# A change to a kernel

A Trainium2 kernel in Tile. Each change is traced through the code before it is run; then its result is given, and at the end why.

## The inputs

From the reference program:

~~~python
D_MODEL = 1024
BATCH = 1
SEQ = 256
DEPTH = 2
GRID_W = 64
CTX_LEN = 256
HEAD_DIM = 64
N_EVEN = (DEPTH + 1) // 2
N_ODD = DEPTH // 2
ROPE_THETA = 10000.0
EPS = 1e-6
ATTN_SCALE = HEAD_DIM ** -0.5
A_HEADS = 8
A_KV_HEADS = 2
A_WINDOW = 128
A_BLOCK = 128
B_HEADS = 8
B_WIN_H = 8
B_WIN_W = 16
C_HEADS = 8
C_KV_HEADS = 2
C_BLOCK = 128
D_CH = 512
HY_ORDER = 2
HY_SHORT = 3
HY_BANDS = 16
HY_EMB = 1 + 2 * HY_BANDS
HY_FFN = 64
HY_MAX_DECAY = math.log(1e-2) / 0.3
HY_MIN_DECAY = math.log(1e-2) / 1.5
A_Q = A_HEADS * HEAD_DIM
A_KV = A_KV_HEADS * HEAD_DIM
B_W = B_HEADS * HEAD_DIM
C_Q = C_HEADS * HEAD_DIM
C_KV = C_KV_HEADS * HEAD_DIM
EVEN_SPLIT = (A_Q, A_KV, A_KV, B_W, B_W, B_W)
ODD_SPLIT = (C_Q, C_KV, C_KV, 3 * D_CH)
EVEN_IN = A_Q + 2 * A_KV + 3 * B_W
ODD_IN = C_Q + 2 * C_KV + 3 * D_CH
EVEN_OUT = A_Q + B_W
ODD_OUT = C_Q + D_CH
N_EXPERTS = 16
N_GROUPS = 4
EXPERTS_PER_GROUP = N_EXPERTS // N_GROUPS
TOP_K = 2
D_EXPERT = 512
F32 = jnp.float32
~~~

The reference program's inputs, by name, type and shape:

~~~text
x: float32 [1, 256, 1024]
c: float32 [1, 1024]
ctx: float32 [1, 256, 1024]
c_ctx: float32 [1024]
w_ada: float32 [2, 1024, 6144]
b_ada: float32 [2, 6144]
norm_g: float32 [2, 2, 1024]
final_g: float32 [1024]
w_in_even: float32 [1, 1024, 2304]
w_out_even: float32 [1, 1024, 1024]
a_sink: float32 [1, 8]
b_rpb: float32 [1, 8, 15, 31]
w_in_odd: float32 [1, 1024, 2304]
w_out_odd: float32 [1, 1024, 1024]
c_qnorm: float32 [1, 64]
c_knorm: float32 [1, 64]
hy_short_w: float32 [1, 3, 1536]
hy_short_b: float32 [1, 1536]
hy_w1: float32 [1, 33, 64]
hy_b1: float32 [1, 64]
hy_f1: float32 [1, 64]
hy_w2: float32 [1, 64, 64]
hy_b2: float32 [1, 64]
hy_f2: float32 [1, 64]
hy_w3: float32 [1, 64, 2048]
hy_b3: float32 [1, 2048]
hy_bias: float32 [1, 2, 512]
w_router: float32 [1024, 16]
b_router: float32 [16]
moe_wg: float32 [2, 16, 1024, 512]
moe_wu: float32 [2, 16, 1024, 512]
moe_wd: float32 [2, 16, 512, 1024]
~~~

## The kernel

This version passes the check below. Parts that the changes do not touch are left out, as marked.

~~~python
import math
from contextlib import ExitStack
from itertools import chain
import numpy as np
import concourse.bass as bass
import concourse.tile as tile
from concourse import mybir
from concourse.bass import ds
from concourse.masks import make_identity
from concourse._compat import with_exitstack
F32 = mybir.dt.float32
F32R = mybir.dt.float32r
BF = mybir.dt.bfloat16
# ... lines 14 to 20 left out
P = 128
D = 1024
KD = 8
EPS = 1e-6
NEG = -1e30
NE = 16
RING, EXTRA = 7, 5
SLOTS = (96, 96)
# ... lines 29 to 33 left out
def _layout(parts):
    at, off = {}, 0
    for name, n in parts:
        at[name] = (off, n)
        off += n
    return at, off
CONST_AT, CONST_N = _layout([
    ("cos", 256), ("sin", 256), ("tri", 256), ("colm", 64), ("upper", 128),
    ("iota", 128), ("tok", 8), ("base", 16), ("rev", 16),
# ... lines 43 to 51 left out
def const_arrays():
# ... lines 53 to 79 left out
    put("iota", np.tile(q, (P, 1)))
# ... lines 81 to 113 left out
def prep(inp):
# ... lines 115 to 119 left out
    out["rows"] = np.concatenate([
# ... lines 121 to 135 left out
    aq = we[:, :512].reshape(D, 2, 4, 64).transpose(0, 2, 1, 3).reshape(D, 512)
# ... lines 137 to 139 left out
    ao = wo[:512].reshape(2, 4, 64, D).transpose(1, 0, 2, 3).reshape(512, D)
# ... lines 141 to 145 left out
    cq = wi[:, :512].reshape(D, 2, 4, 64).transpose(0, 2, 1, 3).reshape(D, 512)
    out["w_in_o"] = np.concatenate([wi[:, 768:1792], wi[:, 512:768], cq, wi[:, 1792:]], 1)
    wo = g["w_out_odd"][0]
    co = wo[:512].reshape(2, 4, 64, D).transpose(1, 0, 2, 3).reshape(512, D)
# ... lines 150 to 155 left out
    out["final_g"] = g["final_g"].reshape(1, D)
# ... lines 157 to 159 left out
    return {k: np.ascontiguousarray(v) for k, v in out.items()}
_INS = ["xin", "rows", "adab", "w_ada", "w_in_e", "w_out_e", "sinkb", "rpb", "w_in_o", "w_out_o", "hyw",
        "w_router", "final_g", "moe_wg", "moe_wu", "moe_wd", "consts", "hyc"]
class Stream:
    def __init__(self, nc, main, specs):
        self.nc, self.specs = nc, specs
        self.pools = {"main": main, "extra": None}
        self.held = {"main": [], "extra": []}
# ... lines 168 to 174 stand in the diff
            if self.pools[key] is None:
                return
            pool, bufs = self.pools[key]
            h = self.held[key]
# ... lines 179 to 185 stand in the diff
        self.ahead()
        t = self.tiles[self.used]
        self.used += 1
        return t
@with_exitstack
def tile_hybrid_flow(ctx, tc, xin, rows, adab, w_ada, w_in_e, w_out_e, sinkb, rpb, w_in_o, w_out_o, hyw,
                     w_router, final_g, moe_wg, moe_wu, moe_wd, consts, hyc, out, dbg=None, cap=128):
    nc = tc.nc
    V, S, G, T, SY = nc.vector, nc.scalar, nc.gpsimd, nc.tensor, nc.sync
    dbg = dbg or {}
    keep = ctx.enter_context(tc.tile_pool(name="keep", bufs=1))
    ring = ctx.enter_context(tc.tile_pool(name="ring", bufs=RING))
# ... lines 198 to 200 left out
    dram = ctx.enter_context(tc.tile_pool(name="dram", bufs=1, space=DRAM))
    def phase(kind):
# ... lines 203 to 206 left out
        bank["bufs"] = dict(acc=2, s=3, tp=2, y=1) if kind[0] == "p" else dict(acc=4, s=0, tp=2, y=2)
    def btile(shape, tag, name):
        return bank["pool"].tile(shape, F32, tag=tag, name=name, bufs=bank["bufs"][tag])
    def acc(name):
        return btile([P, 512], "acc", name)
    def stile(name):
        return btile([P, 512], "s", name)
    def tpt(name):
        return btile([P, 4, P], "tp", name)
# ... lines 216 to 218 left out
    mrow = dram.tile([2, 6, 2, D], F32, name="mrow")
    h2d = [dram.tile([512, D], F32, name="h2d0"), dram.tile([256, D], F32, name="h2d1")]
    caps = [min(cap, n) for n in SLOTS]
    over_tiles = [-(-(TT - c) // P) for TT, c in zip((512, 256), caps)]
    ybuf = [dram.tile([NE * n + 1, D], F32, name=f"ybuf{l}") for l, n in enumerate(SLOTS)]
    yover = [dram.tile([NE * n * P + 1, D], F32, name=f"yover{l}") for l, n in enumerate(over_tiles)]
    kspec = dram.tile([2, 2, 256, 512], F32, name="kspec")
    rows_sb = keep.tile([ROW_N, P], F32, name="rows_sb")
    SY.dma_start(rows_sb, rows)
    xr = keep.tile([P, 4, D], F32, name="xr")
    xv = xin.rearrange("(i p) d -> p i d", p=P)
    cst = keep.tile([P, CONST_N], F32, name="cst")
    def cc(name):
        o, n = CONST_AT[name]
        return cst[:, o : o + n]
    ident = keep.tile([P, P], F32, name="ident")
    make_identity(nc, ident)
# ... lines 236 to 241 left out
    wr = keep.tile([P, KD, NE], F32, name="wr")
# ... lines 243 to 254 left out
    def wtiles(ap, c0, c1, moe=False):
# ... lines 256 to 259 left out
        for k in range(0, v.shape[1], per):
            key = "main"
            if moe:
                key = "main" if nm[0] % (RING + EXTRA) < RING else "extra"
                nm[0] += 1
            r.append((v[:, k : k + per], [P, per, n], key))
        return r
    def ada_specs(l, parts, halves=(0, 1)):
        return sum([wtiles(w_ada[l], q * D + h * 512, q * D + h * 512 + 512) for q in parts for h in halves], [])
    def moe_specs(l):
        r = []
        for e in range(NE + 1):
            if e < NE:
                r += wtiles(moe_wg[l, e], 0, DE, True)
            if e:
                r += wtiles(moe_wd[l, e - 1], 0, D, True)
            if e < NE:
# ... lines 277 to 289 left out
    until_moe0 = len(specs)
# ... lines 291 to 295 left out
    W = Stream(nc, (ring, RING), specs)
    def first():
        ps0 = tpt("ps0")
        T.transpose(ps0[:, 0, 0:ROW_N], rows_sb, ident[:ROW_N, :ROW_N])
# ... lines 300 to 305 left out
    def ada_bias(l, part, pool):
        t = pool.tile([P, 4, P], F32, name=f"ab{l}_{part}", tag="ab", bufs=2)
        G.dma_start(t[:, 0:2], adab[l, part])
        if part in (1, 4):
            G.dma_start(t[:, 2:4], adab[l, 6 + part // 4])
        return t
    def g_ada(l, part, pool, cols=None, vs=(), halves=(0, 1), bias=None):
        t = bias if bias is not None else ada_bias(l, part, pool)
        for half in halves:
            ps = stile(f"ada{l}_{part}_{half}")
            for k in range(KD):
                if k % 4 == 0:
                    w = W.get()
# ... lines 319 to 325 left out
            if part in (1, 4):
                V.scalar_tensor_tensor(dst, dst, 1.0, t[:, 2 + half], op0=ALU.add, op1=ALU.mult)
            if cols is not None:
                yield
            if cols is not None:
                pt = tpt(f"adat{l}_{part}_{half}")
                T.transpose(pt[:, 0], dst, ident)
# ... lines 333 to 342 left out
        for _ in g:
# ... lines 344 to 350 left out
        for _ in side:
# ... lines 352 to 366 left out
        S.activation(rs, ss, AF.Sqrt, bias=epsc, scale=1.0 / D)
# ... lines 368 to 376 left out
        T.matmul(o, al, bh, start=first, stop=False)
        T.matmul(o, ah, bl, start=False, stop=False)
        T.matmul(o, ah, bh, start=False, stop=last)
# ... lines 380 to 400 left out
    class Splits:
        def __init__(self, tiles, n, lead=2, pool_lo=True):
# ... lines 403 to 415 left out
        def fill(self):
            while len(self.queue) <= self.lead:
                g = next(self.src, None)
                if g is None:
                    break
                self.queue.append(g)
# ... lines 422 to 424 left out
    def split_tiles(n, count):
        sp = Splits((W.get() for _ in range(count)), n, 0)
        for _ in range(4 * count):
# ... lines 428 to 478 left out
    def rope(dst, src, pool, nm, n=1):
# ... lines 480 to 487 left out
        G.tensor_tensor(dst, v3(t1), v3(sh), op=ALU.add)
    def g_attend(pool, chunks):
# ... lines 490 to 515 left out
        def weights(u):
# ... lines 517 to 531 left out
            for h in range(2):
                for j in range(n):
                    at = slice(j * w, j * w + w)
# ... lines 535 to 539 left out
        def scale(u):
# ... lines 541 to 546 left out
            for h in range(2):
                for j in range(n):
                    at = slice(j * w, j * w + w)
                    V.tensor_scalar_mul(pr[:, h, at], pr[:, h, at], ls[:, h, j : j + 1])
        def turn(u):
# ... lines 552 to 555 left out
            at = slice(u["qi"] * P, u["qi"] * P + P)
            for h in range(2):
                tp = tpt(f"tp{h}")
# ... lines 559 to 592 left out
    def g_out(l, pool, oh, ol, gate, tiles, ws, k0, lead=2):
        sp = ws if isinstance(ws, Splits) else Splits(ws, 512, lead, pool_lo=False)
# ... lines 595 to 609 left out
    def g_h2(l, i, ti, a, pool, g2, sh2, lg, parts=None):
        h2 = pool.tile([P, D], F32, name=f"h2_{l}_{i}", tag="h2", bufs=4 if l == 0 else 2)
        ss = small.tile([P, 1], F32, name=f"ssm{l}_{i}", tag="ss", bufs=4)
        S.activation(h2, xr[:, ti], AF.Square, accum_out=ss)
        rs = small.tile([P, 1], F32, name=f"rsm{l}_{i}", tag="rs", bufs=4)
        S.activation(rs, ss, AF.Sqrt, bias=epsc, scale=1.0 / D)
        yield
        V.reciprocal(rs, rs)
        V.scalar_tensor_tensor(h2, xr[:, ti], rs, g2[:, a], op0=ALU.mult, op1=ALU.mult)
        G.tensor_add(h2, h2, sh2[:, a])
        S.dma_start(h2d[l][i * P : (i + 1) * P, :], h2)
        yield
        hT = pool.tile([P, KD, P], F32, name=f"h2T_{l}_{i}", tag="h2T", bufs=2)
        for q in range(2):
            tp = tpt(f"h2p{l}_{i}_{q}")
            for k in range(4):
                T.transpose(tp[:, k], h2[:, (q * 4 + k) * P : (q * 4 + k + 1) * P], ident)
            S.activation(hT[:, 4 * q : 4 * q + 4], tp, AF.Copy)
        yield
        for k in range(KD):
            T.matmul(lg[:, i * NE : (i + 1) * NE], hT[:, k], wr[:, k], start=(k == 0), stop=(k == KD - 1))
        if parts:
            rest = pool.tile([P, D], F32, name=f"h2r{l}_{i}", tag="h2r")
            S.activation(parts[:, 0, i], h2, AF.Copy)
            V.tensor_sub(rest, h2, parts[:, 0, i])
            S.activation(parts[:, 1, i], rest, AF.Copy)
            G.tensor_sub(parts[:, 2, i], rest, parts[:, 1, i])
        yield
    def gather(l, dst, idx):
        G.indirect_dma_start(out=dst, out_offset=None, in_=h2d[l], in_offset=bass.IndirectOffsetOnAxis(ap=idx, axis=0),
                             bounds_check=h2d[l].shape[0] - 1, oob_is_err=False)
    def g_route(l, pool, lg, r):
        NT = 4 if l == 0 else 2
        TT = NT * P
        C = caps[l]
        n16 = NT * NE
# ... lines 646 to 648 left out
        def kt(name, shape=None, dt=F32, bufs=1):
            return pool.tile(shape or [P, n16], dt, name=f"{name}{l}", tag=name, bufs=bufs)
        rt = kt
# ... lines 652 to 654 left out
        V.tensor_add(i3(sel), i3(s), sb_bc[:, 8:24].unsqueeze(1).to_broadcast([P, NT, NE]))
        revb = cc("rev")[:, 0:4].unsqueeze(1).to_broadcast([P, NT * 4, 4])
        def first_max(val, mname, ohname):
# ... lines 658 to 660 left out
            V.tensor_tensor(v4(oh), v4(val), bc4(m), op=ALU.is_equal)
            V.tensor_tensor(v4(oh), v4(oh), revb, op=ALU.mult)
            r = rt("rmax", [P, NT * 4])
            V.reduce_max(r, v4(oh), axis=AX.X)
            V.tensor_tensor(v4(oh), v4(oh), bc4(r), op=ALU.is_equal)
            return m, oh
        m1, oh1 = first_max(sel, "m1", "oh1")
        sel2 = rt("sel2")
        V.scalar_tensor_tensor(sel2, oh1, NEG, sel, op0=ALU.mult, op1=ALU.add)
        m2, oh2 = first_max(sel2, "m2", "oh2")
        gs = rt("gs", [P, NT * 4])
        V.tensor_add(gs, m1, m2)
# ... lines 673 to 675 left out
        V.reduce_max(gm, g3(gs), axis=AX.X)
        go = rt("go", [P, NT * 4])
        V.tensor_tensor(g3(go), g3(gs), gb(gm), op=ALU.is_equal)
        V.tensor_tensor(g3(go), g3(go), cc("rev")[:, 0:4].unsqueeze(1).to_broadcast([P, NT, 4]), op=ALU.mult)
        V.reduce_max(gm, g3(go), axis=AX.X)
        V.tensor_tensor(g3(go), g3(go), gb(gm), op=ALU.is_equal)
        A = rt("A")
        V.tensor_add(A, oh1, oh2)
        V.tensor_tensor(v4(A), v4(A), bc4(go), op=ALU.mult)
# ... lines 685 to 687 left out
        pp = tpt(f"pos{l}")
        for i in range(NT):
            o = pp[:, 0, i * NE : (i + 1) * NE]
            for j in range(i):
                T.matmul(o, ones_b, Ab[:, j * NE : (j + 1) * NE], start=(j == 0), stop=False)
            T.matmul(o, upper_b, Ab[:, i * NE : (i + 1) * NE], start=(i == 0), stop=True)
        for i in range(NT):
            T.matmul(pp[:, 1, 0:NE], ones_b, Ab[:, i * NE : (i + 1) * NE], start=(i == 0), stop=(i == NT - 1))
        pos = rt("pos", [P, n16 + NE])
        posm = kt("posm")
        V.scalar_tensor_tensor(posm, pp[:, 0, 0:n16], 1.0, A, op0=ALU.add, op1=ALU.mult)
        V.tensor_scalar_add(posm, posm, -1.0)
        S.activation(pos[:, 0:n16], pp[:, 0, 0:n16], AF.Copy)
        S.activation(pos[:, n16:], pp[:, 1, 0:NE], AF.Copy)
# ... lines 702 to 704 left out
        V.reduce_sum(den, i3(comb), axis=AX.X)
        V.reciprocal(den, den)
        V.tensor_tensor(i3(comb), i3(comb), den.unsqueeze(2).to_broadcast([P, NT, NE]), op=ALU.mult)
        tab = kt("tab", [P, NT, NE, 6], BF)
        tb3 = tok_b.rearrange("p (i a) -> p i a", a=2)[:, 0:NT]
        for a in range(2):
            G.tensor_copy(tab[:, :, :, a], tb3[:, :, a : a + 1].to_broadcast([P, NT, NE]))
        G.tensor_copy(tab[:, :, :, 2:3], cc("one").unsqueeze(1).unsqueeze(2).to_broadcast([P, NT, NE, 1]))
        cb = kt("cb", dt=BF)
# ... lines 714 to 718 left out
        def one_hot(hp, pos_of, off, i, bufs):
            hot = hp.tile([P, P], BF, name=f"hot{l}", tag="hot", bufs=bufs)
            if off:
                hf = hp.tile([P, P], F32, name=f"hotf{l}", tag="hotf", bufs=1)
                V.tensor_scalar(hf, cc("iota"), float(off), pos_of(i), op0=ALU.add, op1=ALU.is_equal)
                V.tensor_copy(hot, hf)
            else:
                V.tensor_scalar(hot, cc("iota"), pos_of(i), None, op0=ALU.is_equal)
            return hot
        ids = kt("ids", [P, NE], I32)
        csl = kt("csl", [P, NE])
        def unpack(src, n, idst, cdst, hp):
            f = hp.tile([P, NE], F32, name=f"idf{l}", tag="idf", bufs=1)[:, 0:n]
            V.tensor_scalar(f, src[:, :, 2], -4096.0, 4096.0, op0=ALU.mult, op1=ALU.add)
            V.tensor_add(f, f, src[:, :, 0])
            V.tensor_add(f, f, src[:, :, 1])
            V.tensor_copy(idst, f)
            V.tensor_copy(f, src[:, :, 5])
            V.tensor_add(f, f, src[:, :, 4])
            V.tensor_add(cdst, f, src[:, :, 3])
        def group(es):
            idp = tpt(f"ids{l}_{es[0]}")
            for e in es:
                for i in range(NT):
                    hot = one_hot(pool, lambda i: posm[:, i * NE + e : i * NE + e + 1], 0, i, 4)
                    o = 6 * (e - es[0])
                    T.matmul(idp[:, 0, o : o + 6], hot, tab[:, i, e], start=(i == 0), stop=(i == NT - 1))
            n = len(es)
            at = slice(es[0], es[0] + n)
            unpack(idp[:, 0, 0 : 6 * n].rearrange("p (e a) -> p e a", a=6), n, ids[:, at], csl[:, at], pool)
        def rest():
            eb = kt("eb", [P, 2, NT])
            pq = kt("pq", [P, 2, NT])
            tmp = rt("rtmp")
            for a, oh in enumerate((oh1, oh2)):
                V.tensor_tensor(v4(oh), v4(oh), bc4(go), op=ALU.mult)
                V.tensor_mul(tmp, pos[:, 0:n16], oh)
                V.reduce_sum(pq[:, a], i3(tmp), axis=AX.X)
                V.tensor_tensor(i3(tmp), i3(oh), cc("base").unsqueeze(1).to_broadcast([P, NT, NE]), op=ALU.mult)
                V.reduce_sum(eb[:, a], i3(tmp), axis=AX.X)
            inm = kt("inm", [P, 2, NT])
# ... lines 760 to 769 stand in the diff
            V.tensor_copy(cmi, cmx)
            r.update(eb=eb, pq=pq, inm=inm, ri=ri, rowi=rowi, cmi=cmi)
        yield
        if l == 0:
# ... lines 774 to 794 stand in the diff
        C, N = caps[l], SLOTS[l]
        yb, yv = ybuf[l], yover[l]
        i3 = lambda t: t.rearrange("p (i e) -> p i e", i=NT)
        posm, tab, ids, csl, one_hot = (r[n] for n in ("posm", "tab", "ids", "csl", "one_hot"))
        lctx = tc.tile_pool(name=f"ml{l}", bufs=1, reuse_waits="tile")
        lp = lctx.__enter__()
        if l == 0:
            gts = [lp.tile([P, D], F32, name=f"gt{l}_{b}", tag=f"gt{b}") for b in range(2)]
            for t in gts:
                G.memset(t, 0.0)
            gather(l, gts[0][0:N], ids[0:N, 0:1])
        def halves(e):
            return [lp.tile([P, KD, N], F32R, name=f"{t}{l}_{e}", tag=t, bufs=2) for t in ("th", "tl")]
        def tokens(e):
            gt = gts[e % 2]
            if e + 1 < NE:
                gather(l, gts[(e + 1) % 2][0:N], ids[0:N, e + 1 : e + 2])
            yield
            th, tl = halves(e)
            new.append((th, tl))
            for q in range(2):
                if q:
                    yield
                tp = tpt(f"gp{l}_{e}_{q}")
                for k in range(4):
                    T.transpose(tp[:, k, 0:N], gt[0:N, (q * 4 + k) * P : (q * 4 + k + 1) * P], ident[0:N, 0:N])
                S.activation(th[:, q * 4 : q * 4 + 4], tp[:, :, 0:N], AF.Copy)
                V.tensor_sub(tl[:, q * 4 : q * 4 + 4], tp[:, :, 0:N], th[:, q * 4 : q * 4 + 4].bitcast(F32))
        def tokens_pe(e):
            hot = [one_hot(lp, lambda i: posm[:, i * NE + e : i * NE + e + 1], 0, i, 4) for i in range(NT)]
            idp = tpt(f"ids{l}_{e}")
            for i in range(NT):
                T.matmul(idp[:, 0, 0:6], hot[i], tab[:, i, e], start=(i == 0), stop=(i == NT - 1))
            V.reduce_sum(csl[:, e : e + 1], idp[:, 0, 3:6], axis=AX.X)
            yield
            th, tl = halves(e)
            new.append((th, tl))
            for q in range(2):
                if q:
                    yield
                tp = tpt(f"gp{l}_{e}_{q}")
                for k in range(4):
                    at = slice((q * 4 + k) * P, (q * 4 + k + 1) * P)
                    for j in range(3):
                        for i in range(NT):
                            T.matmul(tp[:, k, 0:N], parts[:, j, i, at], hot[i][:, 0:N], start=(j == 0 and i == 0), stop=(j == 2 and i == NT - 1))
                S.activation(th[:, q * 4 : q * 4 + 4], tp[:, :, 0:N], AF.Copy)
                V.tensor_sub(tl[:, q * 4 : q * 4 + 4], tp[:, :, 0:N], th[:, q * 4 : q * 4 + 4].bitcast(F32))
        def widen(th, tl, o, ahead=None, at=()):
            for k, hi, lo in split_tiles(512, 2):
                mm3(o[0:N], th[:, k], tl[:, k], hi, lo, k == 0, k == KD - 1)
                if ahead and k in at:
                    next(ahead, None)
        def inner(e, gu, out):
            he = lp.tile([P, DE], F32, name=f"he{l}_{e}", tag="he", bufs=1)
            S.activation(he[0:N], gu[0][0:N], AF.Silu)
            V.tensor_mul(he[0:N], he[0:N], gu[1][0:N])
            yield
# ... lines 853 to 860 stand in the diff
            yield
        def down(e, hh, hl, ahead, at):
            yp = [ypt(f"y{l}_{e}_{b}") for b in range(2)]
            for n, hi, lo in split_tiles(D, 2):
                k, b = n // 2, n % 2
# ... lines 866 to 881 stand in the diff
        run(take(0))
        prev = None
        for e in range(NE + 1):
            if l == 0 and e in (0, 3, 7, 11):
                r["group"](list(range(2, 6) if e == 0 else range(e + 3, min(e + 7, NE))))
            hid = []
            hidden = inner(e - 1, prev, hid) if e else iter(())
            ahead = take(e + 1) if e + 1 < NE else iter(())
            if e < NE:
                cur = new.pop()
# ... lines 892 to 903 stand in the diff
        W.ahead()
        over = nc.values_load(cmi[0:1, 0:1], min_val=0, max_val=TT)
        n_over = over_tiles[l]
        with tc.If(over > C):
            if l == 0:
                gt, ft = gts
            else:
                spare = m1.tile([P, 3, D], F32, name="spare", tag="h2parts")
                gt, ft = spare[:, 0], spare[:, 1]
            G.memset(gt, 0.0)
            with tc.For_i(0, NE, 1) as e:
                pe = lp.tile([P, NT, 1], F32, name=f"fpe{l}", tag="fpe", bufs=1)
                V.tensor_copy(pe, i3(posm)[:, :, ds(e, 1)])
                tab_e = lp.tile([P, NT, 6], tab.dtype, name=f"ftab{l}", tag="ftab", bufs=1)
                V.tensor_copy(tab_e.unsqueeze(2), tab[:, :, ds(e, 1), :])
                for sl in range(n_over):
                    fid = tpt(f"fid{l}_{sl}")
                    for i in range(NT):
                        hot = one_hot(lp, lambda i: pe[:, i], C + sl * P, i, 4)
                        T.matmul(fid[:, 0, 0:6], hot, tab_e[:, i], start=(i == 0), stop=(i == NT - 1))
                    fi = lp.tile([P, 1], I32, name=f"ffi{l}", tag="ffi", bufs=1)
                    fc = lp.tile([P, 1], F32, name=f"ffc{l}", tag="ffc", bufs=1)
                    r["unpack"](fid[:, 0, 0:6].rearrange("p (e a) -> p e a", a=6), 1, fi, fc, lp)
                    gather(l, gt, fi[:, :1])
                    th = ft.rearrange("p (k t) -> p k t", k=KD)
                    for q in range(2):
                        tp = tpt(f"fgp{l}_{q}")
                        for k in range(4):
                            T.transpose(tp[:, k], gt[:, (q * 4 + k) * P : (q * 4 + k + 1) * P], ident)
                        S.activation(th[:, q * 4 : q * 4 + 4], tp, AF.Copy)
                    gu = [acc(f"fgu{l}_{a}") for a in range(2)]
                    for a, ww in enumerate((moe_wg, moe_wu)):
                        for k in range(KD):
                            w = wsp.tile([P, DE], F32, name=f"fw{l}", tag="whi")
                            SY.dma_start(w, ww[l, ds(e, 1), k * P : (k + 1) * P, :].rearrange("a p n -> (a p) n"))
                            T.matmul(gu[a], th[:, k], w, start=(k == 0), stop=(k == KD - 1))
                    he = lp.tile([P, DE], F32, name=f"fhe{l}", tag="he", bufs=1)
                    S.activation(he, gu[0], AF.Silu)
                    V.tensor_mul(he, he, gu[1])
# ... lines 943 to 949 stand in the diff
                    for b in range(2):
                        for k in range(4):
                            w = wsp.tile([P, DE], F32, name=f"fwd{l}", tag="whi")
                            SY.dma_start(w, moe_wd[l, ds(e, 1), k * P : (k + 1) * P, b * 512 : b * 512 + 512].rearrange("a p n -> (a p) n"))
                            T.matmul(yp[b], hT[:, k], w, start=(k == 0), stop=(k == 3))
                        at = slice(b * 512, b * 512 + 512)
                        if l == 0:
                            V.tensor_scalar_mul(yo[:, at], yp[b], fc)
                        else:
                            V.scalar_tensor_tensor(yo[:, at], yp[b], fc, gate5[:, 0, at], op0=ALU.mult, op1=ALU.mult)
                    SY.dma_start(yv[ds(e * (n_over * P) + sl * P, P), :], yo)
            V.tensor_scalar(inm, inm, -1.0, 1.0, op0=ALU.mult, op1=ALU.add)
            V.tensor_scalar_add(pq, pq, -float(C) - NE * n_over * P)
            V.scalar_tensor_tensor(ri, eb, float(n_over * P), pq, op0=ALU.mult, op1=ALU.add)
            V.tensor_mul(ri, ri, inm)
# ... lines 965 to 971 stand in the diff
            SY.dma_start(dbg[name], t)
    def g_filters(pool, hc, hw):
        def hk(name):
            o, n = HY_AT[name]
            return hc[:, o - 1024 : o - 1024 + n]
        def sin_layer(dst, ps, f, b, nm):
            a = pool.tile([64, 256], F32, name="sa" + nm, tag="sa", bufs=1)
            q = pool.tile([64, 256], F32, name="sq" + nm, tag="sqq", bufs=1)
            V.tensor_scalar(a, ps, rcol(b)[0:64], rcol(f)[0:64], op0=ALU.add, op1=ALU.mult)
            V.tensor_scalar(q, a, 1.0 / (2 * math.pi), MAGIC, op0=ALU.mult, op1=ALU.add)
            V.tensor_scalar_add(q, q, -MAGIC)
            for c in TWO_PI:
                V.scalar_tensor_tensor(a, q, -c, a, op0=ALU.mult, op1=ALU.add)
# ... lines 985 to 1001 left out
        for o in range(2):
            fil, abt = [], []
            for i in range(2):
                ps = [(acc if i == 0 else stile)(f"hyf{o}{i}{d}") for d in range(2)]
# ... lines 1006 to 1014 left out
                fil.append(f)
                abt += ab
                if i:
                    for ab in abt[:3]:
                        G.tensor_add(abt[3], abt[3], ab)
                yield
            fils.append(fil)
            abts.append(abt)
        for o in range(2):
            fil = fils[o]
            G.memset(fil[0][1][0:1], 0.0)
# ... lines 1026 to 1032 left out
        for o in range(2):
            fil = fils[o]
            for ci, mat in enumerate(("fc", "fs")):
                m = hk(mat).rearrange("p (i f) -> p i f", i=2)
                for ft in range(2):
# ... lines 1038 to 1040 left out
                    kt = pool.tile([P, 512], F32, name=f"hykt{o}{ci}{ft}", tag="fk", bufs=2)
                    S.activation(kt, ps, AF.Copy)
                    G.dma_start(kspec[o, ci, ft * P : ft * P + P, :], kt)
                    yield
            nrm = tpt(f"hynorm{o}")
# ... lines 1046 to 1048 left out
            V.tensor_scalar(hn, nrm[:, 0, 0:4], EPS, 256.0, op0=ALU.add, op1=ALU.mult)
# ... lines 1050 to 1056 left out
    hh = ph.tile([P, KD, 512], F32R, name="hh0")
    hl = ph.tile([P, KD, 512], F32R, name="hl0")
    with tc.tile_pool(name="l0n", bufs=1, reuse_waits="tile") as pa:
        hw = pa.tile([65, 64 + 64 + 2048], F32, name="hyw_sb")
        hc = pa.tile([P, HY_N - 1024], F32, name="hyk")
        SY.dma_start(hw[:, 0:128], hyw[:, 0:128])
        SY.dma_start(hc[0:33, 0:256], hyc[0:33, 1024:1280])
        W.limit = 2
        W.ahead()
        SY.dma_start(hw[:, 128:], hyw[:, 128:])
        SY.dma_start(hc[:, 256:], hyc[:, 1280:])
        W.limit = 4
        W.ahead()
        for i in range(4):
            SY.dma_start(xr[:, i], xv[:, i])
        W.limit = RING
        W.ahead()
        SY.dma_start(cst, consts)
        SY.dma_start(wr, w_router.rearrange("(k p) e -> p k e", p=P))
        W.limit = len(specs)
        bias = {part: ada_bias(0, part, pa) for part in (1, 0)}
        first()
        def ada_half(part, half):
            run(g_ada(0, part, pa, cols=1 - part, halves=(half,), bias=bias[part]))
        filters = g_filters(pa, hc, hw)
        fill = lambda n=1: [next(filters, None) for _ in range(n)]
        fill(2)
        ada_half(1, 0)
        fill(3)
        S.activation(warm, epsc, AF.Sqrt)
        ada_half(0, 0)
        xn = [norm_row(0, i, pa) for i in range(4)]
        fill(2)
        for th in range(2):
            norm_cols(0, pa, xn, hh, hl, 0, th)
        fill()
        norm_cols(0, pa, xn, hh, hl, 1, 0)
        fill()
        norm_cols(0, pa, xn, hh, hl, 1, 1)
        fill()
        ada_half(1, 1)
        fill()
        ada_half(0, 1)
        fill()
        for kp in range(2, 4):
            for th in range(2):
                norm_cols(0, pa, xn, hh, hl, kp, th)
                fill()
        run(filters)
        V.tensor_copy(upper_b, cc("upper"))
        V.tensor_copy(tok_b, cc("tok"))
        V.tensor_copy(tri_b, cc("tri"))
        V.tensor_copy(ident_b, ident)
# ... lines 1110 to 1113 left out
    with tc.tile_pool(name="l0q", bufs=1, reuse_waits="tile") as pq:
# ... lines 1115 to 1123 left out
        def ev_rope(tile_of, nm):
            def f(c, ps):
                d = tile_of(c)
                S.activation(d[:, 0:256], ps[:, 0:256], AF.Copy)
                rope(d[:, 256:512].unsqueeze(1), ps[:, 256:512], pq, nm)
            return f
        def ev_copy(tile_of):
            def f(c, ps):
                S.activation(tile_of(c), ps, AF.Copy)
# ... lines 1133 to 1140 left out
        sp = Splits((W.get() for _ in range(9)), 256, pool_lo=False)
        for j in range(2):
            run(g_fm(sp, hh, hl, 0, ev_rope(lambda c: q_tile(2 * j + c), "q"), f"qa{j}"))
        run(g_kv(sp, hh, hl, ev_rope(lambda c: k_tile("a"), "k"), vA, "kva"))
        dense = []
        for j in range(2):
            dense += [g_fm(sp, hh, hl, 0, ev_copy(lambda c, j=j: q_tile(4 + 2 * j + c)), f"qb{j}"),
                      g_fm(sp, hh, hl, 0, ev_copy(lambda c, j=j: k_tile(2 * j + c)), f"kb{j}"),
                      g_tok(sp, hh, hl, vB[:, :, 256 * j : 256 * j + 256], f"vb{j}")]
# ... lines 1150 to 1157 left out
        def bias_load(c):
            E = tabs[c] = pe.tile([P, 2, 6, 64], F32, name=f"E{c}", tag="E", bufs=2)
            for rp in range(2):
                for h in range(2):
                    src = bass.AP(tensor=rpb.tensor, offset=rpb.offset + (2 * c + h) * 7 * 128 + (1 - rp) * 128 + 63,
                                  ap=[[wrow - 1, 64], [128, 6], [1, 64]])
                    G.dma_start(E[64 * rp : 64 * rp + 64, h], src)
        def bias_tab(c):
            Ef = tabs[c].rearrange("p h m k -> p (h m) k")
            V.scalar_tensor_tensor(Ef, Ef, 8.0, cc("colm").unsqueeze(1).to_broadcast([P, 12, 64]), op0=ALU.mult, op1=ALU.add)
# ... lines 1168 to 1170 left out
        def chunk_b(c):
            oh[4 + c], ol[4 + c] = htiles(pb, f"o{c}", 1, 512, f"oh{c}_") + htiles(pb, f"p{c}", 1, 512, f"ol{c}_")
            def bias(h, qt, ps):
                m0_ = 2 - 2 * (qt - 2)
                T.matmul(ps[:, 256:512], ident, tabs[c][:, h, m0_ : m0_ + 4, :].rearrange("p m k -> p (m k)"), start=False, stop=True)
            return dict(nm=f"B{c}", q=qs[4 + c], k=ks[c], v=lambda kc, h: vB[:, kc, 128 * c + 64 * h : 128 * c + 64 * h + 64],
                        oh=oh[4 + c], ol=ol[4 + c], bias=bias, sink=None, qtiles=(0, 1, 2, 3), prep=lambda: bias_tab(c))
        def ada_row(l, part):
            at = {1: 0, 0: 1}.get(part)
            return g_ada(l, part, pe, cols=at, vs=() if at is not None else ((0, 1) if l == 0 else (1,)))
        gate = {}
        def first_out():
            yield from g_out(0, pb, oh, ol, gate[0], [(i, i, i // 2) for i in range(4)], (W.get() for _ in range(2)), 0)
        second = Splits((W.get() for _ in range(2)), 512, pool_lo=False)
        def ahead_out():
            second.fill()
# ... lines 1187 to 1190 left out
        fill = chain(ada_row(0, 2), gate_rows(), ada_row(0, 4), ada_row(0, 3), first_out(),
                     ada_row(0, 5), ada_row(1, 1), ada_row(1, 0), ahead_out())
        weave(g_attend(pq, [chunk_b(c) for c in range(4)]), fill, 1.3)
# ... lines 1194 to 1198 left out
    oactx.__exit__(None, None, None)
    pectx.__exit__(None, None, None)
    m0ctx = tc.tile_pool(name="m0", bufs=1, reuse_waits="tile")
    m0 = m0ctx.__enter__()
    route0 = {}
    with tc.tile_pool(name="mp0", bufs=1, reuse_waits="tile") as pp_:
        g2 = bcast(0, 4, pp_, (0, 1))
        sh2 = bcast(0, 3, pp_, (0, 1))
# ... lines 1207 to 1213 stand in the diff
        hs = [g_h2(0, i, i, i // 2, pp_, g2, sh2, lg) for i in range(4)]
        for _ in range(5):
            next(ob)
        S.activation(warm, epsc, AF.Sqrt)
        for i in range(4):
            next(ob, None)
            next(hs[i])
            if i:
# ... lines 1222 to 1226 left out
            if i < 3:
                next(hs[i + 1])
            next(hs[i])
    pbctx.__exit__(None, None, None)
    g5ctx = tc.tile_pool(name="g50", bufs=1, side="right", reuse_waits="tile")
    gate5 = bcast(0, 5, g5ctx.__enter__(), (0, 1))
    exctx = tc.tile_pool(name="extra0", bufs=EXTRA, side="right", reuse_waits="tile")
    W.extra((exctx.__enter__(), EXTRA))
# ... lines 1235 to 1241 stand in the diff
    exctx.__exit__(None, None, None)
    m0ctx.__exit__(None, None, None)
    phase("p1")
    hxctx = tc.tile_pool(name="l1h", bufs=1, reuse_waits="tile")
    ph = hxctx.__enter__()
    hh = ph.tile([P, KD, 512], F32R, name="hh1")
    hl = ph.tile([P, KD, 512], F32R, name="hl1")
    uctx = tc.tile_pool(name="l1u", bufs=1, reuse_waits="tile")
    uc = uctx.__enter__().tile([P, 12, 256], F32, name="uc")
    def ev_u(c0):
        def f(c, ps):
            cu = c0 + c
            w = lambda j: rcol("sw")[:, j * 12 + cu : j * 12 + cu + 1]
            S.activation(uc[:, cu], ps, AF.Identity, bias=rcol("sb")[:, cu : cu + 1], scale=w(1))
            V.scalar_tensor_tensor(uc[:, cu, 1:256], ps[:, 0:255], w(0), uc[:, cu, 1:256], op0=ALU.mult, op1=ALU.add)
            V.scalar_tensor_tensor(uc[:, cu, 0:255], ps[:, 1:256], w(2), uc[:, cu, 0:255], op0=ALU.mult, op1=ALU.add)
        return f
    order = tc.manual_schedule()
    order.__enter__()
    sp = Splits((W.get() for _ in range(9)), 256, pool_lo=False)
    with tc.tile_pool(name="l1n", bufs=1, side="right", reuse_waits="tile") as pa:
# ... lines 1263 to 1275 stand in the diff
        W.ahead()
        for i in (2, 3):
            xn[i] = norm_row(1, i, pa)
        for kp in range(4):
            norm_cols(1, pa, xn, hh, hl, kp, 1)
        def context():
            for i in (0, 1):
                combine(0, gate5, i, ys[i])
                yield
            for i in (0, 1):
                xn[i] = norm_row(1, i, pa)
                yield
            for kp in range(4):
                norm_cols(1, pa, xn, hh, hl, kp, 0)
                yield
        dense = chain(*[g_fm(sp, hh, hl, 256, ev_u(2 * j), f"uv{j}") for j in range(2)])
# ... lines 1292 to 1294 left out
    dump("x2", xr)
# ... lines 1296 to 1305 left out
    G.dma_start(hc, hyc[:, 0:1024])
    def g_qk(raw, gain, last, nm):
# ... lines 1308 to 1310 left out
        ms = tpt("ms" + nm)
        for i in range(4):
            T.matmul(ms[:, 0, 2 * i : 2 * i + 2], sq[:, i * P : i * P + P], cc("blk")[:, 0:P:64], start=True, stop=True)
# ... lines 1314 to 1318 left out
        G.tensor_copy(wide, rs.rearrange("p (i h) -> p i h", i=4).unsqueeze(3).to_broadcast([P, 4, 2, 64]))
        yield
        sc = tpt("sc" + nm)
        for i in range(4):
            T.matmul(sc[:, i], wide[:, i].rearrange("p h f -> p (h f)"), ident, start=True, stop=True)
        yield
        V.scalar_tensor_tensor(raw, raw, gain, sc.rearrange("p a b -> p (a b)"), op0=ALU.mult, op1=ALU.mult)
        last(raw)
        yield
    def ev_k(c, ps):
        raw = po.tile([P, 512], F32, name="rawk", tag="scr", bufs=2)
        S.activation(raw, ps, AF.Copy)
        def last(nn):
            S.activation(kC[:, 0:256], nn[:, 0:256], AF.Copy)
            rope(kC[:, 256:512].unsqueeze(1), nn[:, 256:512], pool, "k1")
        later.append(g_qk(raw, rcol("kn"), last, "k"))
    def ev_q(c0):
        got = []
        def f(c, ps):
            if c == 0:
                got.append(po.tile([P, 512], F32, name=f"rawq{c0}", tag="scr", bufs=2))
            S.activation(got[0][:, c * 256 : c * 256 + 256], ps, AF.Copy)
            if c == 1:
                later.append(g_qk(got[0], rcol("qn"), lambda nn: rope(qC[:, c0 : c0 + 2], nn, pool, "q1", 2), f"q{c0}"))
# ... lines 1343 to 1346 left out
    def hy_load(o):
        K = [[None] * 2, [None] * 2]
        for ci in range(2):
            for ft in range(2):
                K[ci][ft] = pool.tile([P, 512], F32, name=f"K{o}{ci}{ft}", tag="K", bufs=4)
                G.dma_start(K[ci][ft], kspec[o, ci, ft * P : ft * P + P, :])
        return K
    def g_hyf(o, K):
        zq = pool.tile([P, 2, 4, 256], F32, name=f"zt{o}", tag="pt").rearrange("p a b c -> p (a b c)")
        zt = [zq[:, i * 512 : i * 512 + 512] for i in range(2)]
        for i in range(2):
            tp = tpt(f"zp{o}{i}")
            for c in range(4):
                T.transpose(tp[:, c], uc[:, c, i * P : i * P + P], ident)
            S.activation(zt[i], tp.rearrange("p a b -> p (a b)"), AF.Copy)
        yield
        for ft in range(2):
            zs = [stile(f"Z{o}{ft}{ci}") for ci in range(2)]
            for ci, mat in enumerate(("dc", "ds")):
# ... lines 1366 to 1371 left out
            for ci in range(2):
                V.tensor_mul(K[ci][ft], zs[0], K[ci][ft])
                (G.tensor_add if ci else G.tensor_sub)(K[ci][ft], K[ci][ft], t[ci])
            yield
    def g_hyb(o, Y):
        for c in range(4):
            yp = tpt(f"yc{o}{c}").rearrange("p a b -> p (a b)")
            n = 0
            for ci, mat in enumerate(("dc", "ds")):
                for ft in range(2):
                    T.matmul(yp[:, 0:256], Y[ci][ft][:, c * P : c * P + P], hk(mat)[:, ft], start=(n == 0), stop=(n == 3))
                    n += 1
            j = o * 4 + c
            S.activation(uc[:, c], uc[:, c], AF.Copy, scale=rcol("hb")[:, j : j + 1])
            V.scalar_tensor_tensor(uc[:, c], yp[:, 0:256], hyn[:, j : j + 1], uc[:, c], op0=ALU.mult, op1=ALU.add)
            V.tensor_mul(uc[:, c], uc[:, c], uc[:, 4 * (o + 1) + c])
            if o == 1:
                S.activation(oh[4 + c], uc[:, c], AF.Copy)
                V.tensor_sub(ol[4 + c], uc[:, c], oh[4 + c].bitcast(F32))
            yield
    def chunk_c(c):
        return dict(nm=f"C{c}", q=qC[:, c], k=kC, v=lambda kc, h: vt1[:, kc, 64 * h : 64 * h + 64], oh=oh[c], ol=ol[c], bias=None,
                    sink=None, qtiles=(2, 3))
    K0 = hy_load(0)
    weave(g_hyf(0, K0), chain(*[g_fm(sp, hh, hl, 256, ev_u(4 + 2 * j), f"ug{j}") for j in range(2)]), 1.5)
# ... lines 1397 to 1402 left out
    weave(tail_side(), chain(g_kv(sp, hh, hl, ev_k, vt1, "kvc"), *[g_fm(sp, hh, hl, 256, ev_q(2 * j), f"qc{j}") for j in range(2)]), 1.0)
    class Part:
        def tile(self, shape, dt, name, tag, bufs):
            return po.tile(shape, dt, name=name, tag="scr", bufs=2)
    def second_half():
        yield from chain(*[g_fm(sp, hh, hl, 256, ev_u(8 + 2 * j), f"uh{j}") for j in range(2)])
        yield from g_ada(1, 2, Part(), vs=(1,))
# ... lines 1410 to 1424 left out
    m1ctx = tc.tile_pool(name="m1", bufs=1, reuse_waits="tile")
    m1 = m1ctx.__enter__()
# ... lines 1427 to 1429 left out
    fg = pb.tile([P, D], F32, name="fg")
    G.dma_start(fg, final_g[0].partition_broadcast(P))
# ... lines 1432 to 1434 left out
    ob = [g_out(1, pg, oh, ol, gate2, [(i, 2 + i, 0) for i in range(2)], (W.get() for _ in range(2)), k0) for k0 in (0, 4)]
# ... lines 1436 to 1438 left out
    route1 = {}
    parts = m1.tile([P, 3, 2, D], BF, name="h2parts", tag="h2parts")
    lg = ypt("lg1")
    hs = [g_h2(1, i, 2 + i, 0, pg, g2, sh2, lg, parts) for i in range(2)]
    for _ in range(3):
# ... lines 1444 to 1449 left out
    for _ in range(3):
        for i in range(2):
            next(hs[i])
    gate5 = bcast(1, 5, pb, (1,))
    run(g_route(1, m1, lg, route1))
    pgctx.__exit__(None, None, None)
    order.__exit__(None, None, None)
    l1ctx.__exit__(None, None, None)
    exctx = tc.tile_pool(name="extra1", bufs=EXTRA, side="right", reuse_waits="tile")
    W.extra((exctx.__enter__(), EXTRA))
    W.ahead()
    dump("x3", xr)
# ... lines 1462 to 1470 stand in the diff
            SY.dma_start(out[i * P : (i + 1) * P, :], xr[:, 2 + i])
    m1ctx.__exit__(None, None, None)
    pbctx.__exit__(None, None, None)
    exctx.__exit__(None, None, None)
    bank["ctx"].__exit__(None, None, None)
def _two_pi():
    c1 = np.float32(6.28125)
    c2 = np.float32(2 * math.pi - float(c1))
    c3 = np.float32(2 * math.pi - float(c1) - float(c2))
    return [float(c1), float(c2), float(c3)]
TWO_PI = _two_pi()
_OUTS = [((256, 1024), 'float32')]
def kernel(**inputs):
# ... lines 1484 to 1489 left out
    for name in _INS:
        a = host[name]
        arrays[f"in_{name}_dram"] = a
        args.append(nc.dram_tensor(f"in_{name}_dram", a.shape, mybir.dt.from_np(a.dtype), kind="ExternalInput").ap())
    for i, (shape, dtype) in enumerate(_OUTS):
        dt = mybir.dt.from_np(np.dtype(dtype))
        args.append(nc.dram_tensor(f"out_{i}_dram", shape, dt, kind="ExternalOutput").ap())
# ... lines 1497 to 1500 left out
~~~

## The check

Each version is built for the chip and then run in the instruction-level simulator with its race detector on. The run must end, and the outputs must be finite and agree with the reference within bounds. A version can fail by a data race, a semaphore race, a deadlock, NaN or inf, wrong values, a read of memory that it has not written, or a refusal by the build. The simulator fills memory that was never written with NaN and refuses most reads of bytes that still belong to an earlier tile. Tile gives a tile its slot at its first write; tiles of one tag take their slots in the order in which the code first writes them, while other ready work may be reordered; a deadlock over slots is found when the kernel is built.

## Change 1, to the kernel above

~~~diff
--- before.py
+++ after.py
@@ -168,7 +168,7 @@
         self.tiles, self.used, self.limit = [], 0, len(specs)
     def extra(self, pool):
         self.pools["extra"], self.held["extra"] = pool, []
-    def ahead(self):
+    def ahead(self, eng=None):
         while len(self.tiles) < self.limit:
             j = len(self.tiles)
             src, shape, key = self.specs[j]
@@ -179,7 +179,7 @@
             if len(h) >= bufs and h[-bufs] >= self.used:
                 return
             t = pool.tile(shape, F32, name="wt", tag="wt")
-            self.nc.sync.dma_start(t, src)
+            (eng or self.nc.sync).dma_start(t, src)
             self.tiles.append(t)
             h.append(j)
     def get(self):
@@ -760,10 +760,15 @@
             V.tensor_scalar(inm, pq, C - 0.5, None, op0=ALU.is_lt)
             ri = kt("ri", [P, 2, NT])
             rowi = keep.tile([P, 2 * NT], I32, name=f"rowi{l}")
+            zero = float((NE - 1) * SLOTS[l])
+            late = kt("late", [P, 2, NT])
+            V.tensor_scalar(late, eb, NE - 1.5, None, op0=ALU.is_gt)
             V.scalar_tensor_tensor(ri, eb, float(SLOTS[l]), pq, op0=ALU.mult, op1=ALU.add)
-            V.tensor_scalar_add(ri, ri, -float(NE * SLOTS[l]))
+            V.scalar_tensor_tensor(ri, ri, -zero, late, op0=ALU.add, op1=ALU.add)
             V.tensor_mul(ri, ri, inm)
-            V.tensor_scalar_add(rowi, ri.rearrange("p a i -> p (a i)"), float(NE * SLOTS[l]))
+            V.tensor_scalar(late, late, -1.0, 1.0, op0=ALU.mult, op1=ALU.add)
+            V.tensor_mul(ri[:, :, NT - 2 :], ri[:, :, NT - 2 :], late[:, :, NT - 2 :])
+            V.tensor_scalar_add(rowi, ri.rearrange("p a i -> p (a i)"), zero)
             cmx = rt("cmx", [P, 1])
             V.reduce_max(cmx, pos[:, n16:], axis=AX.X)
             cmi = kt("cmi", [P, 1], I32)
@@ -774,21 +779,18 @@
             group([0, 1])
         r.update(posm=posm, tab=tab, ids=ids, csl=csl, group=group, rest=rest, unpack=unpack, one_hot=one_hot, pos=pos)
         yield
-    def combine_get(l, qp, src, rows_, i, tags=("yg", "yh"), bufs=2):
+    def combine_get(l, ys, src, rows_, i):
         NT = 4 if l == 0 else 2
-        ys = []
-        for a, tg in enumerate(tags):
-            t = qp.tile([P, D], F32, name=f"{tg}c{l}_{i}", tag=tg, bufs=bufs)
+        for a, t in enumerate(ys):
             G.indirect_dma_start(out=t, out_offset=None, in_=src,
                                  in_offset=bass.IndirectOffsetOnAxis(ap=rows_[:, a * NT + i : a * NT + i + 1], axis=0))
-            ys.append(t)
         return ys
-    def combine(l, gate5, i, ys):
+    def combine(l, gate5, i, ys, eng=V):
         ix = i if l == 0 else 2 + i
-        V.tensor_add(ys[0], ys[0], ys[1])
+        eng.tensor_add(ys[0], ys[0], ys[1])
         if l == 0:
-            V.tensor_mul(ys[0], ys[0], gate5[:, i // 2])
-        V.tensor_add(xr[:, ix], xr[:, ix], ys[0])
+            eng.tensor_mul(ys[0], ys[0], gate5[:, i // 2])
+        eng.tensor_add(xr[:, ix], xr[:, ix], ys[0])
     def moe(l, r, gate5, parts=None):
         NT = 4 if l == 0 else 2
         TT = NT * P
@@ -853,8 +855,7 @@
             tp = tpt(f"hp{l}_{e}")
             for k in range(4):
                 T.transpose(tp[:, k, 0:N], he[0:N, k * P : (k + 1) * P], ident[0:N, 0:N])
-            hh = lp.tile([P, 4, P], F32R, name=f"hh{l}_{e}", tag="hh", bufs=2)[:, :, 0:N]
-            hl = lp.tile([P, 4, P], F32R, name=f"hl{l}_{e}", tag="hl", bufs=2)[:, :, 0:N]
+            hh, hl = (lp.tile([P, 4, N], F32R, name=f"{t}{l}_{e}", tag=t, bufs=2) for t in ("hh", "hl"))
             S.activation(hh, tp[:, :, 0:N], AF.Copy)
             V.tensor_sub(hl, tp[:, :, 0:N], hh.bitcast(F32))
             out += [hh, hl]
@@ -866,16 +867,55 @@
                 mm3(yp[b][0:N], hh[:, k], hl[:, k], hi, lo, k == 0, k == 3)
                 if ahead and n in at:
                     next(ahead, None)
-            yo = lp.tile([P, D], F32, name=f"yo{l}_{e}", tag="yo", bufs=2)
             ce = csl[0:N, e : e + 1]
+            last = e == NE - 1
+            if last:
+                others(yp, ce)
+            if l == 0 or not last:
+                yo = lp.tile([P, D], F32, name=f"yo{l}_{e}", tag="yo", bufs=2)
             if l == 0:
                 S.activation(yo[0:N, 0:512], yp[0][0:N], AF.Copy, scale=ce)
-                V.tensor_scalar_mul(yo[0:N, 512:1024], yp[1][0:N], ce)
+                if last:
+                    S.activation(yo[0:N, 512:1024], yp[1][0:N], AF.Copy, scale=ce)
+                else:
+                    V.tensor_scalar_mul(yo[0:N, 512:1024], yp[1][0:N], ce)
+            elif not last:
+                gated(yo, yp, ce)
+            if l == 0 or not last:
+                S.dma_start(yb[e * N + last : e * N + last + N, :], yo[0:N])
+        def gated(yo, yp, ce):
+            for b in range(2):
+                at = slice(b * 512, b * 512 + 512)
+                V.scalar_tensor_tensor(yo[0:N, at], yp[b][0:N], ce, gate5[0:N, 1 - l, at], op0=ALU.mult, op1=ALU.mult)
+        ex = {}
+        def others_slots():
+            t = lp.tile([P, 2, P], F32, name=f"hotT{l}", tag="hotT", bufs=1)
+            tp = tpt(f"hotp{l}")
+            for i in range(2):
+                hot = lp.tile([P, P], F32, name=f"hotx{l}_{i}", tag="hotx", bufs=1)
+                j = (NT - 2 + i) * NE + NE - 1
+                V.tensor_scalar(hot, cc("iota"), posm[:, j : j + 1], None, op0=ALU.is_equal)
+                T.transpose(tp[:, i], hot, ident)
+            S.activation(t, tp[:, 0:2], AF.Copy)
+            ex["hot"] = t
+        def others_rows():
+            if l == 0:
+                d = gts + [lp.tile([P, D], F32, name=f"yr{t}", tag=t) for t in ("yi", "yj")]
             else:
-                for b in range(2):
-                    at = slice(b * 512, b * 512 + 512)
-                    V.scalar_tensor_tensor(yo[0:N, at], yp[b][0:N], ce, gate5[0:N, 0, at], op0=ALU.mult, op1=ALU.mult)
-            S.dma_start(yb[e * N : e * N + N, :], yo[0:N])
+                d = m1.tile([P, 3, D], F32, name="yr", tag="h2parts")
+                d = [d[:, 0], d[:, 1], d[:, 2], lp.tile([P, D], F32, name="yrj", tag="yj")]
+            ex["rows"] = [combine_get(l, d[2 * i : 2 * i + 2], yb[0 : (NE - 1) * N + 1, :], r["rowi"], NT - 2 + i) for i in range(2)]
+        def others(yp, ce):
+            for i, eng in enumerate((V, G)):
+                combine(l, gate5, NT - 2 + i, ex["rows"][i], eng)
+            yx = lp.tile([P, D], F32, name=f"yx{l}", tag="yo", bufs=2)
+            gated(yx, yp, ce)
+            for b in range(2):
+                at = slice(b * 512, b * 512 + 512)
+                for i in range(2):
+                    o = acc(f"last{l}_{b}{i}")
+                    T.matmul(o, ex["hot"][0:C, i], yx[0:C, at], start=True, stop=True)
+                    V.tensor_add(xr[:, 2 + i, at], xr[:, 2 + i, at], o)
         take = tokens if l == 0 else tokens_pe
         at = AT[l]
         new = []
@@ -892,12 +932,19 @@
                 gu = [acc(f"gu{l}_{e}_{a}") for a in range(2)]
                 widen(*cur, gu[0], chain(hidden, ahead), at[0])
             run(hidden)
+            if l == 0 and e == NE:
+                W.limit = until_moe0 + RING
+                W.ahead(S)
             if e:
                 down(e - 1, *hid, ahead, at[1])
             if e < NE:
                 widen(*cur, gu[1], ahead, at[2])
                 prev = gu
             run(ahead)
+            if e == NE - 2:
+                others_slots()
+            if e == NE - 1:
+                others_rows()
             if e == 1:
                 r["rest"]()
         eb, pq, inm, ri, cmi = (r[n] for n in ("eb", "pq", "inm", "ri", "cmi"))
@@ -943,7 +990,7 @@
                     tp = tpt(f"fhp{l}")
                     for k in range(4):
                         T.transpose(tp[:, k], he[:, k * P : (k + 1) * P], ident)
-                    hT = lp.tile([P, 4, P], F32, name=f"fhT{l}", tag="hh", bufs=2)
+                    hT = lp.tile([P, 4, P], F32, name=f"fhT{l}", tag="th", bufs=2)
                     S.activation(hT, tp, AF.Copy)
                     yp = [ypt(f"fy{l}_{b}") for b in range(2)]
                     yo = lp.tile([P, D], F32, name=f"fyo{l}", tag="yo", bufs=2)
@@ -965,7 +1012,7 @@
             rowo = lp.tile([P, 2 * NT], I32, name=f"rowo{l}", tag="rowo", bufs=1)
             V.tensor_scalar_add(rowo, ri.rearrange("p a i -> p (a i)"), float(NE * n_over * P))
             for i in range(NT):
-                combine(l, gate5, i, combine_get(l, lp, yv, rowo, i, ("yo", "yo")))
+                combine(l, gate5, i, combine_get(l, [lp.tile([P, D], F32, name=f"fy{l}_{i}{a}", tag="yo", bufs=2) for a in range(2)], yv, rowo, i))
         lctx.__exit__(None, None, None)
     def dump(name, t):
         if name in dbg:
@@ -1207,7 +1254,7 @@
         zr = pp_.tile([1, D], F32, name="zr")
         G.memset(zr, 0.0)
         for l in range(2):
-            G.dma_start(ybuf[l][NE * SLOTS[l] : NE * SLOTS[l] + 1, :], zr)
+            G.dma_start(ybuf[l][(NE - 1) * SLOTS[l] : (NE - 1) * SLOTS[l] + 1, :], zr)
             G.dma_start(yover[l][NE * over_tiles[l] * P : NE * over_tiles[l] * P + 1, :], zr)
         lg = ypt("lg0")
         ob = g_out(0, pb, oh, ol, gate[0], [(i, i, i // 2) for i in range(4)], second, 4)
@@ -1235,7 +1282,7 @@
     W.ahead()
     run(g_route(0, m0, lg, route0))
     order.__exit__(None, None, None)
-    W.limit = until_moe0 + 3
+    W.limit = until_moe0
     dump("x1", xr)
     phase("m0")
     moe(0, route0, gate5)
@@ -1263,13 +1310,8 @@
         xn = {}
         ys = {}
         def get(i):
-            ys[i] = combine_get(0, pa, ybuf[0], route0["rowi"], i)
+            ys[i] = combine_get(0, [pa.tile([P, D], F32, name=f"{t}{i}", tag=t, bufs=2) for t in ("yg", "yh")], ybuf[0], route0["rowi"], i)
         S.activation(warm, epsc, AF.Sqrt)
-        for i in (2, 3):
-            get(i)
-        sp.fill()
-        for i in (2, 3):
-            combine(0, gate5, i, ys[i])
         for i in (0, 1):
             get(i)
         W.limit = len(specs)
@@ -1462,9 +1504,7 @@
     phase("m1")
     moe(1, route1, gate5, parts)
     with tc.tile_pool(name="fin", bufs=1, reuse_waits="tile") as qp:
-        ys = [combine_get(1, qp, ybuf[1], route1["rowi"], i) for i in range(2)]
         for i in range(2):
-            combine(1, gate5, i, ys[i])
             junk = qp.tile([P, D], F32, name=f"junk{i}", tag="junk", bufs=2)
             rs = rstd(2 + i, junk, f"f{i}")
             V.scalar_tensor_tensor(xr[:, 2 + i], xr[:, 2 + i], rs, fg, op0=ALU.mult, op1=ALU.mult)
~~~

### Trace

1. The diff in order.
   - `ahead(eng)`: weight loads may be issued from another queue.
   - `rest`: new tile `late`; zero row moves from 1536 to 1440; expert 15 rows shift by 1.
   - `combine_get` takes tiles; `combine` takes an engine.
   - `hh`/`hl` become [128,4,96].
   - `down`: expert 15 goes through `others`, PSUM tag `acc`, SBUF tag `yo`; yb rows 1441 to 1536.
   - `others_slots` (`hotT`, `hotx`, `tp`), `others_rows` (`gts`, `yi`, `yj`, or `h2parts`, `yj`).
   - Loop: `W.limit = until_moe0 + RING`, `W.ahead(S)` at e=16; calls at e=14 and e=15.
   - Overflow: `fhT` to tag `th`, its tiles made at the call.
   - Zero row written at 1440; limit before moe 0 is `until_moe0`.
   - Layer 1 entry: tiles 2 and 3 no longer gathered, `sp.fill()` gone. Final block: no gather or combine.

2. Row arithmetic. `zero` = 15*96 = 1440. Expert 3, pos 5: 293 - 1440 + 0 = -1147, then +1440 gives 293. Expert 14, pos 95: 1439. Expert 15, pos 0: `late` is 1, giving 1, then 1441; pos 95 gives 1536. Not in capacity: `inm` is 0, row 1440. For tiles NT-2 and NT-1, `1 - late` zeroes expert 15, so row 1440. The slice `[:, :, NT - 2 :]` covers both picks a=0,1. The old code computed `eb*96 + pq` as a row, so `base` is the expert number and the threshold 14.5 isolates expert 15. Integers below 2^24 stay exact.

3. Does yb hold those rows? `ybuf` has 16*96+1 = 1537 rows. The last write is `yb[1440 + 1 : 1440 + 1 + 96]`, rows 1441 to 1536, inside. Expert 14 ends at 1439. Row 1440 is written only by `zr` in `mp0`, for both layers, and nothing overwrites it. In bounds, with no double use.

4. Early gather. `others_rows` runs at the end of e=15, when `down(14)` has been issued, so experts 0 to 14 have traced writes. `r["rowi"]` was set by `rest` at e=1. The source `yb[0:1441]` overlaps all those writes and the zero row, so Tile makes the gather wait on their DMA completion. The Trainium skill's DMA page says a DMA reading what another wrote needs that completion wait; the DRAM tile gives the dependency. The later write at 1441 and up is disjoint, and the indices for tiles 2,3 never exceed 1440. No race.

5. Destinations, layer 0: `gts` hold gathered tokens. `tokens(15)` reads `gts[1]` inside e=14's `ahead`; at e=15 `ahead` is empty and no gather follows. The new gather writes all 128 rows of both, after their readers. In the overflow block, `G.memset(gt, 0.0)` refills one, and `ft` is written in full before the matmul. No stale row.

6. Destinations, layer 1: `yr` [128,3,1024] F32 is 12288 B; `h2parts` BF [128,3,2,1024] is 12288 B, one slot. Could `yr` deadlock on `parts`? `parts` is last read by `tokens_pe(15)` at e=14, earlier in code. `spare` comes third under that tag, after `others` has read `yr` at e=16. The order holds.

7. `others_slots` at e=14: j = (NT-2+i)*16+15 picks expert 15 of the last two tiles, in layer 0 tiles 2,3, in layer 1 tiles 0,1. `hotx` has one buffer; the first is read by its transpose before the second is written. Transposes of fp32 into fp32 write `tp[:, 0]` and `tp[:, 1]`; the copy reads exactly these. The result has slots on partitions and tokens on the free dim.

8. `others`. `combine` on tile 2 uses V, on tile 3 uses G; all operands are SBUF, so GpSimd is legal. Gate index i//2 is 1 in layer 0; layer 1 adds without a gate, as its yb rows already carry it. `gated` uses `gate5[:, 1 - l]`: index 1 in layer 0, index 0 in layer 1, where `bcast(1, 5, pb, (1,))` supplies one row. Its PSUM inputs number one, `yp[b]`, legal by the skill's PSUM page. Matmul: lhsT [C,128], rhs [C,512], output [128,512], one bank. C = min(cap,96), within the 96 written rows of `yx`. Empty slots have weight 0 and finite `yp`, so zero times finite. `V.tensor_add(xr, xr, o)` has one PSUM input.

9. PSUM slots. `acc` has 4 buffers in the m phase. The first four live at e=16 follow `gu` of experts 14 and 15. Experts 15's `gu` pair is read in `inner(15)`, completed by `run(hidden)` before `down(15)`. So the four `last` tiles wait only for earlier readers. `yp` under `y` (2) is read by `gated` and by the scaled copies; the next `y` tiles come later. No cycle.

10. Tag `yo` with two buffers: yo13, yo14, `yx`, yo15. `yx` waits for the DMA of yo13, yo15 for that of yo14. Each writes rows 0:96 and reads the same. In layer 1 the last `yo` is not made and nothing is stored, while no reader of expert 15 rows remains there: both tiles are the late ones.

11. Can `W.ahead(S)` block ACT for ever? Moe specs number 96 (wg, wu, wd of 16 experts, two tiles each: `split_tiles(512, 2)` covers 8 k, `split_tiles(D, 2)` covers 4). Indices mod 12 below 7 are main; the last main one is 90, part of wg15, already gotten at e=16. The pending wd15 tiles, 94 and 95, are in `extra`. So all 7 main slots have earlier consumers, and the seven loads depend only on code issued before. ACT instructions that those consumers need also stand earlier. Later `get` calls find `len(tiles) == limit`. No cycle. ACT loads are HWDGE, plain fp32, legal.

12. Limit `until_moe0` covers every moe 0 tile, so `W.get` inside the loop never indexes past `tiles`. Layer 1 starts with 7 of its tiles; `W.limit = len(specs)` follows before more are needed in the printed lines. The removed `sp.fill()` only pulled its first groups early; `Splits.fill` pulls on later use, though its consuming lines are left out.

13. Readers after removal. `norm_row(1, i)` for i=2,3 reads `xr` finished by `others`, plus overflow combines for all tiles. Tiles 0,1 still gather and combine, with expert 15 rows at 1441 and up. The final block reads `xr[:, 2 + i]` finished in `moe(1)`. Each contribution is added once.

14. `fhT` is 2048 B under `th` of 8*96*4 = 3072 B; it fits, and the token halves are dead by then. Overflow recomputes `ri` from `eb` and `pq`, neither altered by `late`. Names `fy0_00` and `fy0_0` differ.

15. Space. Layer 0 adds `yi`, `yj` 8192, `hotT` 1024, `hotx` 512, `late` 32 and saves 2048 in `hh`/`hl`: about 7.5 KiB net. Layer 1 adds about 3.5 KiB. The pool totals rest on left-out lines and cannot be formed.

16. Weighing: no fault stands. The riskiest access is the e=15 gather from `yb` before expert 15 is stored; `yb[0 : (NE - 1) * N + 1, :]` with late picks sent to row 1440 closes it. The remaining doubt is SBUF room, and the forecast is a pass.

Verdict before the run: it passes the check (chance of passing: 82 in 100).

### Result

The version passed the check.

## Why change 1 passed

A near version deadlocked:

~~~text
DeadlockException: Deadlock detected!
Tile yrgt0_7248 (needed by I-7254, InstDMACopy from kernel.py::783) is waiting for a slot of tag 'gt0' of pool 'ml0' (bufs=1); all of that tag's slots are held by gt0_0_3597.
Tile yrgt1_7249 (needed by I-7257, InstDMACopy from kernel.py::783) is waiting for a slot of tag 'gt1' of pool 'ml0' (bufs=1); all of that tag's slots are held by gt0_1_3598.
Tile wt_8123 (needed by I-8124, InstDMACopy from kernel.py::182) is waiting for a slot of tag 'wt' (without tag= or offset=, a tile's tag is its name) of pool 'ring' (bufs=7); all of that tag's slots are held by wt_7276, wt_7278, wt_7280, wt_7282, wt_7284, wt_7286, wt_7288.
[cut]
~~~

From that version to this one (the hunks that bear on the fault; 3 others are left out):

~~~diff
--- before.py
+++ after.py
@@ -899,9 +901,9 @@
         def others_rows():
             if l == 0:
-                d = [lp.tile([P, D], F32, name=f"yr{t}", tag=t) for t in ("gt0", "gt1", "yi", "yj")]
+                d = gts + [lp.tile([P, D], F32, name=f"yr{t}", tag=t) for t in ("yi", "yj")]
             else:
                 d = m1.tile([P, 3, D], F32, name="yr", tag="h2parts")
                 d = [d[:, 0], d[:, 1], d[:, 2], lp.tile([P, D], F32, name="yrj", tag="yj")]
-            ex["rows"] = [combine_get(l, d[2 * i : 2 * i + 2], yb, r["rowi"], NT - 2 + i) for i in range(2)]
+            ex["rows"] = [combine_get(l, d[2 * i : 2 * i + 2], yb[0 : (NE - 1) * N + 1, :], r["rowi"], NT - 2 + i) for i in range(2)]
         def others(yp, ce):
             for i, eng in enumerate((V, G)):
~~~

The likeliest place to break was the layer 0 destination of the early gather. It is traced at e=15, before `down(15)`, while the overflow block traced later still uses `gt, ft = gts`. A tile keeps its slot until its last accessor, by the language's release rule, so both old tiles stay alive past `others`.

The near version asked for fresh tiles under `"gt0", "gt1"`, each tag with `bufs=1`. Its message names the cycle's start: `yrgt0_7248` waits for a slot held by `gt0_0_3597`, and `yrgt1_7249` for one held by `gt0_1_3598`. The holders' later uses stand in the overflow block, which is scheduled as one unit and whose `combine` reads and writes `xr` after the gather's consumers in `others` wrote it, so those uses cannot move ahead of the gather. The `wt_8123` line, with all seven ring slots held, is likely a consequence, since the stalled work sits ahead of it.

Here `d = gts + [...]` writes the existing tiles again. No new slot is needed, and ordinary dependencies order token reads, gather, `combine` and the later `G.memset(gt, 0.0)`. The rule comes from the message and Tile's release description. The moved zero row and the narrowed `yb[0 : (NE - 1) * N + 1, :]` are not what this message reports; their need was not run.

On a chip. No chip run of this version is shown, and a pass in the simulator leaves that open.

The trace in hindsight. Step 5 decided it, but only for stale data: it found the readers done and `ft` rewritten, without saying that `gts` being reused as the same tiles avoids a slot wait. Step 6 asked the slot question only for `h2parts`.

Step 11 is false in "the last main one is 90, part of wg15": by the printed spec order, expert 15's gate tiles are 88 and 89, so 90 is the first tile of wd14. It is taken in `down(14)` at e=15, so the conclusion stands.

Steps 12 and 15 leaned on left-out lines; the pass settles the build's space and the slot order. The other counts recheck, among them 1441 to 1536 and 7.5 KiB.

To carry over. When a change puts new data in a single-buffer tag, check whether the old tile has a later accessor in code, even inside a conditional block; if that accessor depends on work that needs the fresh tile, the fresh tile waits for ever, while writing the same tile again needs no new slot.
